# A change to a kernel

A Trainium2 kernel in raw Bass. Each change is traced through the code before it is run; then its result is given, and at the end why.

## The inputs

From the reference program:

~~~python
D_MODEL = 1024
BATCH = 1
SEQ = 512
DEPTH = 2
GRID_W = 64
CTX_LEN = 256
ROPE_THETA = 10000.0
Q_BLOCK = 128
EPS = 1e-6
CHUNK = 128
A_GROUPS = 4
A_GROUP_DIM = D_MODEL // 8
D_A = A_GROUPS * A_GROUP_DIM
B_HEADS = 8
B_KV_HEADS = 2
B_HEAD_DIM = 128
EV_A_END = 2 * D_A
EV_Q_END = EV_A_END + B_HEADS * B_HEAD_DIM
EV_K_END = EV_Q_END + B_KV_HEADS * B_HEAD_DIM
EV_IN = EV_K_END + B_KV_HEADS * B_HEAD_DIM
EV_OUT = D_A + B_HEADS * B_HEAD_DIM
D_C = D_MODEL // 2
CONV_W = 31
MLA_HEADS = 8
MLA_NOPE = 128
MLA_ROPE = 64
MLA_V = 128
Q_LORA = D_MODEL // 2
KV_LORA = D_MODEL // 4
OD_C_END = 2 * D_C
OD_Q_END = OD_C_END + Q_LORA
OD_IN = OD_Q_END + KV_LORA + MLA_ROPE
OD_OUT = D_C + MLA_HEADS * MLA_V
D_FF = 2816
FFN_CONV_W = 3
kernel_name = "hybrid_gmlp_gqa_conformer_mla_convffn_dit"
_drawn_inputs = setup_inputs
def setup_inputs(seed: int = 0) -> dict:
    key = jax.random.key(seed)
    ks = iter(jax.random.split(key, 40))
    ne, no = (DEPTH + 1) // 2, DEPTH // 2
    def nrm(shape, scale):
        return jax.random.normal(next(ks), shape, jnp.float32) * scale
    def gain(shape):
        return 1.0 + nrm(shape, 0.05)
    return dict(
        x=nrm((BATCH, SEQ, D_MODEL), 1.0),
        c=nrm((BATCH, D_MODEL), 1.0),
        ctx=nrm((BATCH, CTX_LEN, D_MODEL), 1.0),
        c_ctx=nrm((D_MODEL,), 1.0),
        mod_w=nrm((DEPTH, D_MODEL, 6 * D_MODEL), 0.5 * D_MODEL ** -0.5),
        mod_b=nrm((DEPTH, 6 * D_MODEL), 0.02),
        norm_g=gain((DEPTH, 4, D_MODEL)),
        ffn_w_in=nrm((DEPTH, D_MODEL, 2 * D_FF), D_MODEL ** -0.5),
        ffn_conv_w=nrm((DEPTH, FFN_CONV_W, D_FF), FFN_CONV_W ** -0.5),
        ffn_conv_b=nrm((DEPTH, D_FF), 0.02),
        ffn_w_out=nrm((DEPTH, D_FF, D_MODEL), D_FF ** -0.5),
        ev_w_in=nrm((ne, D_MODEL, EV_IN), D_MODEL ** -0.5),
        ev_a_ln=jnp.stack([gain((ne, D_A)), nrm((ne, D_A), 0.02)], axis=1),
        ev_w_s=nrm((ne, A_GROUPS, CHUNK, CHUNK), CHUNK ** -0.5),
        ev_b_s=1.0 + nrm((ne, A_GROUPS, CHUNK), 0.1),
        ev_qk_g=gain((ne, 2, B_HEAD_DIM)),
        ev_w_out=nrm((ne, EV_OUT, D_MODEL), EV_OUT ** -0.5),
        od_w_in=nrm((no, D_MODEL, OD_IN), D_MODEL ** -0.5),
        od_conv_w=nrm((no, CONV_W, D_C), CONV_W ** -0.5),
        od_conv_b=nrm((no, D_C), 0.02),
        od_c_ln=jnp.stack([gain((no, D_C)), nrm((no, D_C), 0.02)], axis=1),
        od_g_cq=gain((no, Q_LORA)),
        od_g_ckv=gain((no, KV_LORA)),
        od_w_uq=nrm((no, Q_LORA, MLA_HEADS * (MLA_NOPE + MLA_ROPE)), Q_LORA ** -0.5),
        od_w_ukv=nrm((no, KV_LORA, MLA_HEADS * (MLA_NOPE + MLA_V)), KV_LORA ** -0.5),
        od_w_out=nrm((no, OD_OUT, D_MODEL), OD_OUT ** -0.5),
    )
def setup_inputs(seed=0):
    import zlib
    import numpy as np
    out = dict(_drawn_inputs(seed))
    spreads = {}
    factors = {'ffn_conv_b': 7.616,
     'ev_b_s': 2.799,
     'ev_qk_g': 8.0,
     'od_conv_b': 56.976,
     'od_g_cq': 8.0,
     'od_g_ckv': 6.766,
     'od_conv_w': 3.437,
     'od_c_ln': 4.201}
    for name, (base, spread) in spreads.items():
        noise = np.random.default_rng([zlib.crc32(name.encode()), seed]).standard_normal(out[name].shape)
        drawn = base * np.exp(spread * noise) if base else spread * noise
        out[name] = jnp.asarray(drawn.astype(out[name].dtype))
    for name, factor in factors.items():
        out[name] = (out[name] * factor).astype(out[name].dtype)
    return out
~~~

## The kernel

This version passes the check below. Parts that the changes do not touch are left out, as marked.

~~~python
from contextlib import ExitStack
import numpy as np
import concourse.bass as bass
from concourse import mybir
P = 128
F32 = mybir.dt.float32
F32R = mybir.dt.float32r
ALU = mybir.AluOpType
ACT = mybir.ActivationFunctionType
AX_X = mybir.AxisListType.X
D = 1024
KD = D // P
LAT, CTX = 512, 256
TOK = LAT + CTX
LT, NT = LAT // P, TOK // P
FF = 2816
JF = FF // P
HEADS = 8
SLOT = 2048
EPS = 1e-6
KIB = 1024
# ... lines 22 to 24 left out
EVO0 = EV0 + N_EVZ
F10 = EVO0 + N_OUT
F20 = F10 + N_FF1
OD0 = F20 + N_FF2
UQ0 = OD0 + N_ODZ
UKV0 = UQ0 + N_UQ
ODO0 = UKV0 + N_UKV
F11 = ODO0 + N_OUT
F21 = F11 + N_FF1
NSLOT = F21 + N_FF2
MODG = 6 * D // 512
# ... lines 36 to 38 left out
def build(nc, x, ctx, cvec, wpack, modw, modb, normg, ffcw, rope_ev, rope_od, qkg, aln, wsT, bs,
          odcw, odcln, gcq, gckv, out):
    es = ExitStack()
    with es:
# ... lines 43 to 48 left out
        R_X, R_HT, R_A = 0, 24 * KIB, 72 * KIB
        R_RAW, R_WH, R_WL, R_MOD, R_GM, R_C = (138 * KIB, 154 * KIB, 170 * KIB, 186 * KIB, 194 * KIB, 202 * KIB)
        X = at("X", R_X, [P, NT, D])
# ... lines 52 to 54 left out
        w_hi = [at(f"w_hi{i}", R_WH + i * 8 * KIB, [P, SLOT], F32R) for i in range(2)]
        w_lo = [at(f"w_lo{i}", R_WL + i * 8 * KIB, [P, SLOT], F32R) for i in range(2)]
# ... lines 57 to 60 left out
        gmB = at("gmB", R_GM, [P, 2, D])
# ... lines 62 to 82 left out
        ssq = const("ssq", [P, 64])
        rstd = const("rstd", [P, 64])
# ... lines 85 to 90 left out
        xn = at("xn", R_A, [P, NT, D])
# ... lines 92 to 95 left out
        A_ff = at("A_ff", R_A, [P, JF, TOK])
        A_ff_lat = at("A_ff_lat", R_A, [P, JF, LAT])
        cat_ev = at("cat_ev", R_A, [P, 12, TOK])
        cat_od = at("cat_od", R_A, [P, 12, LAT])
        a_hi = [at(f"a_hi{i}", R_HT + 3 * i * KIB, [P, TOK], F32R) for i in range(2)]
        a_lo = [at(f"a_lo{i}", R_HT + (6 + 3 * i) * KIB, [P, TOK], F32R) for i in range(2)]
        O = at("O", R_HT + 12 * KIB, [P, NT, D])
# ... lines 103 to 152 left out
        PS = es.enter_context(nc.psum_tensor("PS", [P, 8, 512], F32))
# ... lines 154 to 170 left out
        OUTS = {"evo": (12, NT), "ffo0": (JF, NT), "odo": (12, LT), "ffo1": (JF, LT)}
        def adds(stage, what):
            if stage in NORMS:
                return {"tr": KD, "hi": KD, "aff": KD, "lo_odd": KD // 2, "lo_even": KD // 2}.get(what, NORMS[stage])
            kt, tiles = OUTS[stage]
            return {"diag": len(gate_chunks(tiles)), "row": len(gate_chunks(tiles)),
                    "a_hi": 2 * kt, "a_lo": 2 * kt, "a_used": 2 * kt, "acc": 2 * tiles, "ssq": 2 * tiles,
                    "o_copy": 2 * tiles}.get(what, tiles)
        def family(stage):
            return NORMS if stage in NORMS else (OUTS if stage in OUTS else None)
        def S(stage, what):
            name = {id(NORMS): "pre", id(OUTS): "out"}.get(id(family(stage)), stage)
            if (name, what) not in sems:
                sems[(name, what)] = sem(f"{name}_{what}")
            return sems[(name, what)]
        def since(stage, what):
            stages = family(stage)
            return sum(adds(other, what) for other in list(stages)[:list(stages).index(stage)])
# ... lines 189 to 199 left out
        def round_hi(act, n, i=None):
# ... lines 201 to 207 left out
            nc.scalar.activation(w_hi[r][:, :], raw_slot(n)[:, :], ACT.Copy).then_inc(wh_ready, 1)
# ... lines 209 to 213 left out
        def weights(pe, n, i=None):
            pe.wait_ge(wl_ready, (0 if i is None else i) * 2 + (n + 1))
# ... lines 216 to 224 left out
        def feature_slot(ns, n, tok, between=lambda step: None, pair=2):
            b, r = 3 * (ns % 2), n % 2
            last = None
            for mt in range(pair):
                for k in range(KD):
                    cols = slice(k * 256 + mt * P, k * 256 + mt * P + P)
# ... lines 231 to 238 left out
        def token_slot(ns, n, tiles, width, between=lambda step: None):
            b, r = 3 * (ns % 2), n % 2
            last = None
            for t in range(tiles):
                o = PS[:, b + t // 2, (t % 2) * 256:(t % 2) * 256 + width]
                for k in range(KD):
                    between(t * KD + k)
                    wc = slice(k * 256, k * 256 + width)
# ... lines 247 to 253 left out
        def w_load(sp, n, i=None):
            r, more = n % 2, (0 if i is None else i)
            if n >= N_MOD0 + 2:
                sp.wait_ge(wl_ready, more * 2 + (n - 1))
            src = wpack[n] if i is None else wpack[bass.ds(i * 2 + n, 1)].rearrange("a p c -> (a p) c")
            sp.dma_start(w_raw[r][:, :], src).then_inc(landed[r], 16)
        def m_load(sp, q, i=None, step=0):
            r, more = q % 2, (0 if i is None else i)
            if q >= 2:
                sp.wait_ge(m_used, more * step + (q - 1))
            src = modw[q] if i is None else modw[bass.ds(i * step + q, 1)].rearrange("a p c -> (a p) c")
            sp.dma_start(m_raw[r][:, :], src).then_inc(m_landed[r], 16)
        def m_round(act, q, i=None):
# ... lines 267 to 270 left out
            nc.scalar.activation(m_hi[r][:, :], m_raw[r][:, :], ACT.Copy).then_inc(m_hi_ready, 1)
# ... lines 272 to 284 left out
        def m_turn(pe, g, i=None):
            more = 0 if i is None else i
# ... lines 287 to 295 left out
        def m_rows(dve, g, i=None, bank=MODBANK):
            more = 0 if i is None else i
# ... lines 298 to 304 left out
        def m_columns(dve, g, i=None):
            more = 0 if i is None else i
            dve.wait_ge(m_sel_ready, more + (g + 1))
            layer, c0 = g // MODG, 4 * (g % MODG)
            cs = slice(c0, c0 + 4) if i is None else bass.ds(i * 4 + c0, 4)
            nc.vector.tensor_tensor(modc[:, layer, cs, :], PS[:, SELBANK, 0:8].rearrange("p (m s) -> p m s", s=2),
                                    modb_sb[:, layer, cs].unsqueeze(2).to_broadcast([P, 4, 2]), ALU.add).then_inc(m_evac, 1)
# ... lines 312 to 314 left out
        def power(pool, st, col, done="rstd", count=1):
            pool.wait_ge(S(st, "mean"), count)
            nc.gpsimd.tensor_tensor(col, col, halfneg[:, 0:col.shape[1]], ALU.pow).then_inc(S(st, done), 1)
        def prenorm_gain(dve, layer, which):
            o = 3 * which
            nc.vector.scalar_tensor_tensor(
                out=prescale[:, :, :], in0=modc[:, layer, (o + 1) * KD:(o + 2) * KD, :], scalar=1.0,
                in1=ng[:, layer, 2 * which, :].unsqueeze(2).to_broadcast([P, KD, 2]), op0=ALU.add, op1=ALU.mult)
        def pre_mean(dve, st, t):
            dve.wait_ge(S(st, "ssq"), since(st, "ssq") + t + 1)
            nc.vector.tensor_scalar(rstd[:, 8 + t:9 + t], ssq[:, 16 + t:17 + t], 1.0 / D, EPS, ALU.mult, ALU.add)\
                .then_inc(S(st, "mean"), 1)
        def pre_xn(dve, st, t):
            dve.wait_ge(S(st, "rstd"), since(st, "rstd") + t + 1)
            nc.vector.tensor_scalar(xn[:, t, :], X[:, t, :], rstd[:, 8 + t:9 + t], None, ALU.mult)\
                .then_inc(S(st, "xn"), 1)
        def prenorm_dve(dve, st, layer, which, tiles):
            o, w = 3 * which, tiles * P
            for k in range(KD):
                dve.wait_ge(S(st, "tr"), since(st, "tr") + k + 1)
                if k >= 2:
                    dve.wait_ge(S(st, "hi"), since(st, "hi") + k - 1)
                    if k % 2:
                        dve.wait_ge(S(st, "lo_odd"), since(st, "lo_odd") + k // 2)
                tmp = pre_tmp[k % 2]
                for s, (a, b) in enumerate(((0, LAT), (LAT, w))[:1 + (w > LAT)]):
                    last = nc.vector.tensor_scalar(tmp[:, a:b], pre_bank(k, s)[:, 0:b - a], prescale[:, k, s:s + 1],
                                                   modc[:, layer, o * KD + k, s:s + 1], ALU.mult, ALU.add)
                last.then_inc(S(st, "aff"), 1)
                if k % 2 == 1:
                    j = k - 1
                    dve.wait_ge(S(st, "hi"), since(st, "hi") + k)
                    nc.vector.tensor_tensor(HTl[:, j, 0:w], pre_tmp[0][:, 0:w], HTh[:, j, 0:w].bitcast(F32),
                                            ALU.subtract).then_inc(S(st, "lo_even"), 1)
                    dve.wait_ge(S(st, "lo_even"), since(st, "lo_even") + k // 2 + 1)
        def prenorm_pool(pool, st, tiles):
            w = tiles * P
            for t in range(tiles):
                pool.wait_ge(S(st, "mean"), since(st, "mean") + t + 1)
                nc.gpsimd.tensor_tensor(rstd[:, 8 + t:9 + t], rstd[:, 8 + t:9 + t], halfneg[:, 0:1], ALU.pow)\
                    .then_inc(S(st, "rstd"), 1)
            for k in range(1, KD, 2):
                pool.wait_ge(S(st, "hi"), since(st, "hi") + k + 1)
# ... lines 358 to 368 stand in the diff
            for k in range(KD):
                act.wait_ge(S(st, "aff"), since(st, "aff") + k + 1)
                nc.scalar.activation(HTh[:, k, 0:w], pre_tmp[k % 2][:, 0:w], ACT.Copy).then_inc(S(st, "hi"), 1)
        def pre_transposes(pe, st, k, tiles):
            if k == 0:
                pe.wait_ge(S(st, "xn"), since(st, "xn") + tiles)
            if k >= 2:
                pe.wait_ge(S(st, "aff"), since(st, "aff") + k - 1)
            for t in range(tiles):
                last = nc.tensor.transpose(pre_bank(k, t // LT)[:, t % LT * P:t % LT * P + P],
                                           xn[:, t, k * P:(k + 1) * P], ident[:, :])
            last.then_inc(S(st, "tr"), 1)
        def pre_step(pe, st, step, tiles):
# ... lines 382 to 384 left out
            if step < KD:
                if step % 2:
                    pe.wait_ge(S(st, "lo_odd"), since(st, "lo_odd") + step // 2 + 1)
                else:
                    pe.wait_ge(S(st, "lo_even"), since(st, "lo_even") + step // 2 + 1)
                if step + 2 < KD:
                    pre_transposes(pe, st, step + 2, tiles)
        def out_ktiles(kt):
            per = (kt + 3) // 4
            return [(h * per + k // 4, k % 4, h, k) for h in range(2) for k in range(kt)]
        OUTB = (0, 1, 2, 6, 7, 3)
        def out_pe(pe, st, n0, kt, tiles, before=None):
            if before is not None:
                pe.wait_ge(S(before, "evac"), JF - 1)
            for q, (s, j, h, k) in enumerate(out_ktiles(kt)):
                n = n0 + s
                if j == 0:
                    weights(pe, n)
                if 2 <= q < 2 + len(gate_chunks(tiles)):
                    if q == 2 and before is not None:
                        pe.wait_ge(S(before, "evac"), JF)
                    pe.wait_ge(S(st, "diag"), since(st, "diag") + q - 1)
# ... lines 407 to 429 stand in the diff
                    pe.drain().then_inc(w_used, 1)
        def part_hi(act, st, q, kt, tiles, A):
            k = q % kt
            nc.scalar.activation(a_hi[q % 2][:, 0:tiles * P], A[:, k, :], ACT.Copy).then_inc(S(st, "a_hi"), 1)
        def part_lo(dve, st, q, kt, tiles, A):
            dve.wait_ge(S(st, "a_hi"), since(st, "a_hi") + q + 1)
            nc.vector.tensor_tensor(a_lo[q % 2][:, 0:tiles * P], A[:, q % kt, :], a_hi[q % 2][:, 0:tiles * P].bitcast(F32),
                                    ALU.subtract).then_inc(S(st, "a_lo"), 1)
        def out_act(act, st, n0, kt, tiles, A, n_next, before=None):
            def squares(h):
                for t in range(tiles):
                    act.wait_ge(S(st, "acc"), since(st, "acc") + h * tiles + t + 1)
                    nc.scalar.activation(junk2[:, (t % 2) * 512:(t % 2) * 512 + 512], PS[:, OUTB[t], :], ACT.Square,
                                         accum_out=ssq[:, 2 * t + h:2 * t + h + 1]).then_inc(S(st, "ssq"), 1)
                    if t % 2:
                        act.drain()
            for q, (s, j, h, k) in enumerate(out_ktiles(kt)):
                if q >= 2:
                    act.wait_ge(S(st, "a_used"), since(st, "a_used") + q - 1)
                if q >= 2 or before is None:
                    if before is not None and q == 2:
                        act.wait_ge(S(before, "evac"), JF)
# ... lines 452 to 458 stand in the diff
                        round_hi(act, n_next)
            squares(1)
        def out_dve(dve, st, n0, kt, tiles, A, layer, which, n_next, before=None):
            gate = 3 * which + 2
            nc.vector.tensor_tensor(gmcol[:, :, :], modc[:, layer, gate * KD:(gate + 1) * KD, :],
                                    ng[:, layer, 2 * which + 1, :].unsqueeze(2).to_broadcast([P, KD, 2]), ALU.mult)
            chunks = gate_chunks(tiles)
            def gate_row(c):
                if 1 <= c <= len(chunks):
                    s, half = chunks[c - 1]
                    dve.wait_ge(S(st, "row"), since(st, "row") + c)
                    nc.vector.tensor_copy(gmB[:, s, half * 512:half * 512 + 512], PS[:, 4 + (c - 1) % 2, :])
                if 0 <= c < len(chunks):
                    s, half = chunks[c]
                    dve.drain()
                    nc.vector.tensor_tensor(
# ... lines 475 to 500 stand in the diff
                        take_lo(dve, n_next)
            if which == 0:
# ... lines 503 to 528 stand in the diff
                return []
            return list(range(q0, q0 + 8)) if ns == 1 else list(range(q0 + 8 + 4 * (ns - 2), q0 + 8 + 4 * (ns - 2) + 4))
        def ffn_pe(pe, st, n0, tok, q0, g0, norm):
            def slot(ns, i=None):
                n = n0 + ns
                weights(pe, n, i)
                if ns >= 2:
                    pe.wait_ge(S(st, "evac"), (0 if i is None else i * 2) + (ns - 1))
                grans = ffn_grans(ns, q0, i)
                places = (3, 4, 7, 8, 11, 12, 14, 15) if ns == 1 else (5, 7, 11, 13)
                def between(step):
# ... lines 540 to 543 left out
                    if q0 is not None and step == 10 and ns == 2:
# ... lines 545 to 548 left out
            with pe.Fori(0, JF // 2 - 2) as i:
                slot(2, i)
                slot(3, i)
            slot(2, JF // 2 - 2)
            slot(3, JF // 2 - 2)
        def ffn_act(act, st, layer, n0, tok, q0, after):
            def slot(u, i, last=False):
# ... lines 556 to 560 left out
                ii = 0 if i is None else i
                act.wait_ge(S(st, "tap"), ii * 2 + (u + 1))
                act.wait_ge(w_used, ii * 2 + (n0 + u + 1))
                if last:
                    after()
                nc.scalar.activation(y[:, 0:LAT], PS[:, b, :], ACT.Identity, bias=cws[u2][:, 3:4], scale=cws[u2][:, 1:2])
                if tok > LAT:
                    nc.scalar.activation(y[:, LAT:TOK], PS[:, b + 2, 0:256], ACT.Identity, bias=cws[u2][:, 3:4],
                                         scale=cws[u2][:, 1:2])
# ... lines 570 to 572 left out
                act.wait_ge(S(st, "conv"), ii * 2 + (u + 1))
# ... lines 574 to 576 left out
            with act.Fori(0, JF // 2 - 3) as i:
                slot(2, i)
                slot(3, i)
            for i in (JF // 2 - 3, JF // 2 - 2):
                slot(2, i)
                slot(3, i, i == JF // 2 - 2)
        def ffn_dve(dve, st, layer, n0, tok, A, q0, g0, after):
            def slot(u, i, last_slot=False):
                y, b, u2 = yb[u % 2], 3 * (u % 2), u % 2
                ii = 0 if i is None else i
# ... lines 587 to 589 left out
                if q0 is not None and u == 2:
                    m_columns(dve, g0, i)
                nc.vector.tensor_copy(cws[u2][:, :], cw[:, layer, bass.ds(ii * 2 + u, 1), :].rearrange("p a b -> p (a b)"))\
                    .then_inc(S(st, "tap"), 1)
                if last_slot:
                    after()
                dve.wait_ge(S(st, "mid"), ii * 2 + (u + 1))
                streams = ((0, LAT, PS[:, b, :]),) + (((LAT, TOK, PS[:, b + 2, 0:256]),) if tok > LAT else ())
                for w, dst, src in ((0, 1, 0), (2, 0, 1)):
                    for a, e, g in streams:
                        n = e - a - 1
                        last = nc.vector.scalar_tensor_tensor(
                            out=y[:, a + dst:a + dst + n], in0=g[:, src:src + n], scalar=cws[u2][:, w:w + 1],
                            in1=y[:, a + dst:a + dst + n], op0=ALU.mult, op1=ALU.add)
                    if w == 0:
                        dve.drain()
                last.then_inc(S(st, "conv"), 1)
# ... lines 607 to 627 left out
        def attn_pe(pe, st, odd, extra=lambda u: None):
# ... lines 629 to 679 left out
        def attn_act(act, st, odd, scale, extra=lambda u: None):
            U = units(odd)
            PT, Pb = (PTo, Pod) if odd else (PTe, Pe)
            def q_copy(u):
# ... lines 684 to 686 left out
                nc.scalar.activation(qTe[u % 2][:, :], PS[:, 6, 0:P], ACT.Copy).then_inc(S(st, "qT"), 1)
            def exps(u):
# ... lines 689 to 692 left out
                nc.scalar.activation(Pb[u % len(Pb)][:, 0:nk * P], ps2(2 * (u % 2), nk * P), ACT.Exp,
                                     bias=rmax[:, u % 2:u % 2 + 1], scale=scale,
                                     accum_out=rsum[:, u % 2:u % 2 + 1]).then_inc(S(st, "exp"), 1)
# ... lines 696 to 699 left out
            for u, (h, t, nk, k0) in enumerate(U):
# ... lines 701 to 705 left out
                nc.scalar.activation(PT[u % 2][:, 0:nk * P], ps2(4, nk * P), ACT.Copy).then_inc(S(st, "pT"), 1)
# ... lines 707 to 709 left out
        def attn_dve(dve, st, odd, scale, cat, extra):
            U = units(odd)
            Pb = Pod if odd else Pe
            def maxima(u):
# ... lines 714 to 719 left out
                nc.vector.tensor_scalar(m, m, -scale, None, ALU.mult).then_inc(S(st, "max"), 1)
# ... lines 721 to 733 left out
                    maxima(u + 2)
                extra(u)
                dve.wait_ge(S(st, "o"), u + 1)
                nc.vector.tensor_copy(cat[:, 4 + h, t * P:(t + 1) * P], PS[:, 7, 0:P]).then_inc(S(st, "ocopy"), 1)
        def rotate(dve, x0, x1, cs, sn, tA, tB):
            nc.vector.tensor_tensor(tA, x1, sn, ALU.mult)
            nc.vector.tensor_tensor(tB, x0, sn, ALU.mult)
            nc.vector.tensor_tensor(x0, x0, cs, ALU.mult)
            nc.vector.tensor_tensor(x1, x1, cs, ALU.mult)
            dve.drain()
            nc.vector.tensor_tensor(x0, x0, tA, ALU.subtract)
# ... lines 745 to 751 stand in the diff
        @block.sync
        def _(sp):
            for n in range(N_MOD0):
                if n == 6:
                    load_const(sp, "x", X[:, 0:LT, :], x.rearrange("(t p) d -> p t d", p=P))
                    load_const(sp, "x", X[:, LT:NT, :], ctx.rearrange("(t p) d -> p t d", p=P))
                sp.dma_start(mod_raw[n][:, :], wpack[n]).then_inc(mod_landed[n], 16)
            w_load(sp, EV0)
            w_load(sp, EV0 + 1)
            m_load(sp, 0)
            m_load(sp, 1)
            with sp.Fori(0, N_EVZ // 2) as i:
                for u in range(2):
                    w_load(sp, EV0 + 2 + u, i)
                    for r in range(8):
                        m_load(sp, 2 + 8 * u + r, i, 16)
            n = EV0 + 2 + N_EVZ
            with sp.Fori(0, (F10 + 2 - n) // 2) as i:
                for u in range(2):
                    w_load(sp, n + u, i)
            q = N_EVZ * KD + 2
            w_load(sp, F10 + 2)
            w_load(sp, F10 + 3)
            for r in range(8):
                m_load(sp, q + r)
            q += 8
            with sp.Fori(0, JF // 2 - 3) as i:
                for u in range(2):
                    w_load(sp, F10 + 4 + u, i)
                    for r in range(4):
                        m_load(sp, q + 4 * u + r, i, 8)
            n, q = F10 + JF - 2, q + 8 * (JF // 2 - 3)
            for u in range(2):
                w_load(sp, n + u)
                for r in range(4):
                    if q < NGRAN:
                        m_load(sp, q)
                    q += 1
            n += 2
            with sp.Fori(0, (NSLOT - n) // 2) as i:
                for u in range(2):
                    w_load(sp, n + u, i)
            if (NSLOT - n) % 2:
                w_load(sp, NSLOT - 1)
            for t in range(LT):
                sp.wait_ge(S("ffo1", "x"), since("ffo1", "x") + t + 1)
                sp.dma_start(out[t * P:(t + 1) * P, :], X[:, t, :]).then_inc(stored, 16)
            sp.wait_ge(stored, 16 * LT)
        @block.gpsimd
        def _(pool):
# ... lines 802 to 810 left out
            for qk, s in enumerate(QK_SLOTS):
                power(pool, "evz", rstd[:, 12 * qk:12 * qk + 12], count=qk + 1)
                pool.wait_ge(S("evz", "xn"), qk + 1)
# ... lines 814 to 823 left out
                for hh in range(2):
                    x0, x1 = pairs[hh][:, :, :, 0], pairs[hh][:, :, :, 1]
                    nc.gpsimd.tensor_tensor(x0, x0, tA[:, hh], ALU.subtract)
                    nc.gpsimd.tensor_tensor(x1, x1, tB[:, hh], ALU.add)
# ... lines 828 to 830 left out
            for c in range(NT):
                pool.wait_ge(S("gate", "bias"), c + 1)
                cc = cat_ev[:, 0:4, c * P:(c + 1) * P]
                nc.gpsimd.tensor_tensor(cc, cc, sptmp[c % 2][:, :, :], ALU.mult).then_inc(S("gate", "gated"), 1)
# ... lines 835 to 848 left out
        def _(act):
# ... lines 850 to 860 left out
            nc.scalar.activation(s4v[:, :, 0:2], sT[:, :, :], ACT.Copy).then_inc(S("init", "silu"), 1)
# ... lines 862 to 875 left out
            for s in range(N_EVZ):
# ... lines 877 to 882 left out
                if s in QK_SLOTS:
                    qk = QK_SLOTS.index(s)
                    act.wait_ge(S("evz", "copy"), s + 1)
                    for t in range(NT):
                        for hh in range(2):
                            c = 12 * qk + 2 * t + hh
                            j4 = (2 * t + hh) % 4
                            nc.scalar.activation(Zv[:, 0, j4 * P:(j4 + 1) * P], qk_head(s, hh)[:, t, :], ACT.Square,
                                                 accum_out=ssq[:, c:c + 1])
                        if t % 2:
                            act.drain()
                    act.drain().then_inc(S("evz", "ssq"), 1)
# ... lines 895 to 912 left out
            for g in range(2):
                act.wait_ge(S("gate", "ktr"), g + 1)
                nc.scalar.activation(KT[:, g, :], ps2(6, TOK), ACT.Copy).then_inc(S("gate", "kT"), 1)
# ... lines 916 to 931 left out
            for s in range(N_ODZ):
                round_hi(act, OD0 + s + 1)
                if s < 4:
                    act.wait_ge(w_used, OD0 + s + 1)
# ... lines 936 to 939 left out
                if s == 6:
# ... lines 941 to 945 left out
                    act.drain().then_inc(S("odq", "ssq"), 1)
# ... lines 947 to 951 left out
            act.drain().then_inc(S("odkv", "ssq"), 1)
            for k in range(6):
                act.wait_ge(S("odn", "aff"), k + 1)
                if k < 4:
                    nc.scalar.activation(cqh[:, k, :], ev_t[k % 2][:, 0:LAT], ACT.Copy).then_inc(S("odn", "hi"), 1)
                else:
                    nc.scalar.activation(ckh[:, k - 4, :], ev_t[k % 2][:, :], ACT.Copy).then_inc(S("odn", "hi"), 1)
# ... lines 959 to 964 left out
            def channel_norm(u):
                if u == CLN + 1:
                    for j in range(4):
                        act.wait_ge(S("cln", "cent"), j + 1)
                        nc.scalar.activation(sqs[j][:, :], cat_od[:, j, :], ACT.Square).then_inc(S("cln", "sq"), 1)
                if u == CLN + 3:
                    act.wait_ge(S("cln", "var"), 1)
                    nc.scalar.activation(nh_b[:, :], rs_b[:, :], ACT.Sqrt).then_inc(S("cln", "rstd"), 1)
                if u == CLN + 5:
                    for j in range(4):
                        act.wait_ge(S("cln", "nrm"), j + 1)
                        nc.scalar.activation(cat_od[:, j, :], cat_od[:, j, :], ACT.Silu, bias=ccln[:, j, 1:2],
                                             scale=ccln[:, j, 0:1])
# ... lines 978 to 985 left out
        def _(pe):
            pe.wait_ge(S("init", "s4"), 1)
            for n in range(N_MOD0):
# ... lines 989 to 992 left out
                for kk in range(4):
                    k, cols = 4 * r + kk, slice(kk * 512, kk * 512 + 512)
# ... lines 995 to 1004 left out
            pe.wait_ge(S("pre0", "lo_odd"), since("pre0", "lo_odd") + KD // 2)
# ... lines 1006 to 1023 left out
            for c in range(NT):
# ... lines 1025 to 1027 left out
                last.then_inc(S("gate", "sp"), 1)
# ... lines 1029 to 1054 left out
            pe.wait_ge(S("odq", "xn"), 1)
# ... lines 1056 to 1059 left out
            pe.wait_ge(S("odkv", "xn"), 1)
# ... lines 1061 to 1074 left out
            for s in range(2):
                n = UQ0 + s
                weights(pe, n)
                for hh in range(4):
# ... lines 1079 to 1081 left out
                    for k in range(4):
                        cols = slice(k * 512 + hh * P, k * 512 + (hh + 1) * P)
# ... lines 1084 to 1092 left out
            for t in range(LT):
                for k in range(4):
                    wc, tc = slice(k * 512, k * 512 + 512), slice(t * P, (t + 1) * P)
# ... lines 1096 to 1101 left out
            for s in range(2):
                n = UKV0 + s
                weights(pe, n)
                for hh in range(4):
# ... lines 1106 to 1109 left out
                    for k in range(2):
                        cols = slice(k * 1024 + hh * P, k * 1024 + (hh + 1) * P)
# ... lines 1112 to 1115 left out
                for t in range(NT):
# ... lines 1117 to 1122 left out
                    for k in range(2):
                        wc, tc = slice(k * 1024 + 512, k * 1024 + 1024), slice(t * P, (t + 1) * P)
# ... lines 1125 to 1136 left out
            def channel_sums(u):
                if u == CLN:
                    pe.wait_ge(S("cln", "conv"), 1)
                    for j in range(4):
                        last = nc.tensor.matmul(PS[:, 6, :], ones[:, :], cat_od[:, j, :], start=j == 0, stop=j == 3)
                    last.then_inc(S("cln", "sum"), 1)
                if u == CLN + 2:
                    for j in range(4):
                        pe.wait_ge(S("cln", "sq"), j + 1)
                        last = nc.tensor.matmul(PS[:, 6, :], ones[:, :], sqs[j][:, :], start=j == 0, stop=j == 3)
                    last.then_inc(S("cln", "sum2"), 1)
# ... lines 1148 to 1153 left out
        def _(dve):
# ... lines 1155 to 1175 left out
            for t in range(NT + 1):
                if t < NT:
                    pre_mean(dve, "pre0", t)
                if t:
                    pre_xn(dve, "pre0", t - 1)
# ... lines 1181 to 1186 left out
            for s in range(N_EVZ):
# ... lines 1188 to 1190 left out
                if qk is not None:
                    dve.wait_ge(S("evz", "ssq"), qk + 1)
                    nc.vector.tensor_scalar(rstd[:, 12 * qk:12 * qk + 12], ssq[:, 12 * qk:12 * qk + 12], 1.0 / P, EPS,
                                            ALU.mult, ALU.add).then_inc(S("evz", "mean"), 1)
# ... lines 1195 to 1199 left out
                if qk is not None:
                    dve.wait_ge(S("evz", "rstd"), qk + 1)
                    for t in range(NT):
                        for hh in range(2):
                            z, c = qk_head(s - 1, hh)[:, t, :], 12 * qk + 2 * t + hh
                            last = nc.vector.scalar_tensor_tensor(out=z, in0=z, scalar=rstd[:, c:c + 1],
                                                                  in1=qkgb[:, 1 if s == 1 else 0, :], op0=ALU.mult,
                                                                  op1=ALU.mult)
                    last.then_inc(S("evz", "xn"), 1)
# ... lines 1209 to 1222 left out
                if s == 8:
# ... lines 1224 to 1230 left out
                    nc.vector.tensor_scalar(lnmv[:, :, 1], lnmv[:, :, 1], 1.0, EPS, ALU.mult, ALU.add)\
                        .then_inc(S("vln", "mean"), 1)
                    dve.wait_ge(S("vln", "rstd"), 1)
# ... lines 1234 to 1238 left out
                    for op, row in ((ALU.mult, 0), (ALU.add, 1)):
                        for t in range(NT):
                            nc.vector.tensor_tensor(Zv[:, t, :], Zv[:, t, :], alnb[:, row, :], op)
                        dve.drain()
            m_columns(dve, 3 + N_EVZ)
            barrier(dve)
            for c in range(NT):
                dve.wait_ge(S("gate", "sp"), c + 1)
                if c >= 2:
                    dve.wait_ge(S("gate", "gated"), c - 1)
                nc.vector.tensor_tensor(sptmp[c % 2][:, :, :], PS[:, c, :].rearrange("p (g q) -> p g q", q=P),
                                        bsb[:, :].rearrange("p (g q) -> p g q", q=P), ALU.add)\
                    .then_inc(S("gate", "bias"), 1)
# ... lines 1252 to 1266 stand in the diff
                    for j in range(4):
                        g, w = G[:, j, tap:tap + LAT], ccw[:, j, tap:tap + 1]
                        if tap == 0:
                            nc.vector.tensor_scalar(cat_od[:, j, :], g, w, ccw[:, j, 31:32], ALU.mult, ALU.add)
                        else:
                            nc.vector.scalar_tensor_tensor(out=cat_od[:, j, :], in0=g, scalar=w, in1=cat_od[:, j, :],
                                                           op0=ALU.mult, op1=ALU.add)
                    dve.drain()
                done[0] = min(done[0] + n, 31)
            for s in range(N_ODZ):
                take_lo(dve, OD0 + s + 1)
                if s >= 4:
                    conv_taps((3, 3, 2, 1)[s - 4])
                if s == 7:
                    dve.wait_ge(S("odq", "ssq"), 1)
                    nc.vector.tensor_scalar(rstd[:, 0:LT], ssq[:, 0:LT], 1.0 / 512, EPS, ALU.mult, ALU.add)\
                        .then_inc(S("odq", "mean"), 1)
                    dve.wait_ge(S("odq", "rstd"), 1)
                    for t in range(LT):
                        last = nc.vector.tensor_scalar(zq[:, t, :], zq[:, t, :], rstd[:, t:t + 1], None, ALU.mult)
                    last.then_inc(S("odq", "xn"), 1)
                b = 3 * (s % 2)
                dve.wait_ge(w_used, OD0 + s + 1)
# ... lines 1290 to 1298 left out
                elif s < 6:
# ... lines 1300 to 1315 left out
            dve.wait_ge(S("odkv", "ssq"), 1)
            nc.vector.tensor_scalar(rstd[:, 16:16 + NT], ssq[:, 16:16 + NT], 1.0 / 256, EPS, ALU.mult, ALU.add)\
                .then_inc(S("odkv", "mean"), 1)
# ... lines 1319 to 1334 left out
            dve.wait_ge(S("odkv", "rstd"), 1)
            for t in range(NT):
                last = nc.vector.tensor_scalar(zkv[:, t, 0:256], zkv[:, t, 0:256], rstd[:, 16 + t:17 + t], None, ALU.mult)
            last.then_inc(S("odkv", "xn"), 1)
# ... lines 1339 to 1361 left out
                nc.vector.tensor_copy(QR[:, t, :], PS[:, 4 + t, :]).then_inc(S("odu", "qr"), 1)
            dve.drain()
            for s in range(2):
                take_lo(dve, UKV0 + s + 1)
                for hh in range(4):
                    q = 4 * s + hh
                    dve.wait_ge(S("odk", "kmm"), q + 1)
                    nc.vector.tensor_copy(KTn[:, q, :], ps2(2 * (q % 2), TOK)).then_inc(S("odk", "k"), 1)
                    if q in (0, 1, 2, 3):
                        zz = QR[:, q, :].rearrange("p (h i two) -> p h i two", i=32, two=2)
                        rotate(dve, zz[:, :, :, 0], zz[:, :, :, 1], csd[:, 0, q, :].unsqueeze(1).to_broadcast([P, 8, 32]),
# ... lines 1373 to 1379 stand in the diff
                    dve.wait_ge(S("odk", "vmm"), q + 1)
                    nc.vector.tensor_copy(Vod[:, t, 512 * s:512 * s + 512], PS[:, 4 + q % 4, :])\
                        .then_inc(S("odk", "v"), 1)
            for p in range(4):
                dve.wait_ge(S("odu", "rtr"), p + 1)
# ... lines 1385 to 1394 stand in the diff
                    dve.drain()
                    for j in range(4):
                        nc.vector.tensor_tensor(cat_od[:, j, :], cat_od[:, j, :], mu[:, :], ALU.subtract)\
                            .then_inc(S("cln", "cent"), 1)
                if u == CLN + 3:
                    dve.wait_ge(S("cln", "sum2"), 1)
                    nc.vector.tensor_scalar(mu[:, :], PS[:, 6, :], 1.0 / 512, EPS, ALU.mult, ALU.add)
                    dve.drain()
                    nc.vector.reciprocal(rs_b[:, :], mu[:, :]).then_inc(S("cln", "var"), 1)
                if u == CLN + 4:
                    dve.wait_ge(S("cln", "rstd"), 1)
                    nc.vector.tensor_tensor(rs_b[:, :], nh_b[:, :], nh_b[:, :], ALU.mult)
                    dve.drain()
                    nc.vector.tensor_tensor(rs_b[:, :], rs_b[:, :], mu[:, :], ALU.mult)
                    dve.drain()
                    nc.vector.tensor_scalar(rs_b[:, :], rs_b[:, :], -0.5, 1.5, ALU.mult, ALU.add)
                    dve.drain()
                    nc.vector.tensor_tensor(rs_b[:, :], rs_b[:, :], nh_b[:, :], ALU.mult)
                    dve.drain()
                    for j in range(4):
                        nc.vector.tensor_tensor(cat_od[:, j, :], cat_od[:, j, :], rs_b[:, :], ALU.mult)\
# ... lines 1416 to 1427 stand in the diff
        s = np.zeros((P, KD, 256), w.dtype)
        s[:, :, :len(cols)] = w[:, cols].reshape(KD, P, len(cols)).transpose(1, 0, 2)
        out.append(s.reshape(P, SLOT))
    return out
def _slots_out(w):
    kt = w.shape[0] // P
    per = (kt + 3) // 4
    out = []
    for h in range(2):
        t = np.zeros((per * 4, P, 512), w.dtype)
        t[:kt] = w[:, h * 512:h * 512 + 512].reshape(kt, P, 512)
        out += [t[4 * i:4 * i + 4].transpose(1, 0, 2).reshape(P, SLOT) for i in range(per)]
    return out
def _k_cols(w, cols):
    kt = w.shape[0] // P
    return w[:, cols].reshape(kt, P, len(cols)).transpose(1, 0, 2).reshape(P, SLOT)
# ... lines 1444 to 1451 left out
def kernel(x, c, ctx, c_ctx, mod_w, mod_b, norm_g, ffn_w_in, ffn_conv_w, ffn_conv_b, ffn_w_out,
# ... lines 1453 to 1456 left out
    def cols(a):
# ... lines 1458 to 1468 left out
    def ffn(layer):
        w = np.asarray(ffn_w_in[layer])
        return _slots_in(w, [np.concatenate([r(P * j, P * j + P), r(FF + P * j, FF + P * j + P)]) for j in range(JF)]) \
            + _slots_out(np.asarray(ffn_w_out[layer]))
# ... lines 1473 to 1486 left out
    arrays = dict(
        x=np.asarray(x)[0], ctx=np.asarray(ctx)[0], cvec=cvec, wpack=np.stack(slots), modw=mw[4:].reshape(NGRAN, P, 512),
        modb=cols(mod_b), normg=cols(norm_g),
        ffcw=cols(ffc).transpose(0, 1, 3, 2), rope_ev=_rope(128), rope_od=_rope(64),
# ... lines 1491 to 1493 left out
        odcw=cols(occ).transpose(0, 2, 1), odcln=cols(np.asarray(od_c_ln)[0]).transpose(0, 2, 1),
        gcq=cols(np.asarray(od_g_cq)[0]), gckv=cols(np.asarray(od_g_ckv)[0]),
# ... lines 1496 to 1499 left out
    args.append(nc.dram_tensor("out", (LAT, D), F32, kind="ExternalOutput").ap())
    build(nc, *args)
    got = _run(nc, [arrays], core_ids=[0])
    return got.results[0]["out"].reshape(1, LAT, D)
~~~

## The check

Each version is built for the chip and then run in the instruction-level simulator with its race detector on. The run must end, and the outputs must be finite and agree with the reference within bounds. A version can fail by a data race, a semaphore race, a deadlock, NaN or inf, wrong values, a read of memory that it has not written, or a refusal by the build. The simulator fills memory that was never written with NaN and refuses most reads of bytes that still belong to an earlier tile. The race detector takes semaphore waits and drains, with what follows from them, as order. Queue order serves between TensorE's matmuls and transposes, except in the row-tile case below; on another engine it does not order a compute instruction's write after an earlier compute instruction's read, whatever the distance. It also counts as data races, when nothing orders them, two engines on one PSUM bank and 32-partition quadrant, reads included; two matmuls from different row tiles of one tiling mode into one bank and quadrant; and two Pool instructions in which different Q7 cores both read or both write the same 16 partitions, the cores being counted from each operand's start partition. A wait on an engine's compute instruction covers its earlier compute instructions. Most reads of SBUF or PSUM bytes last written under another tensor's name are refused, padding included.

## Change 1, to the kernel above

~~~diff
--- before.py
+++ after.py
@@ -358,11 +358,16 @@
                 nc.gpsimd.tensor_tensor(HTl[:, k, 0:w], pre_tmp[1][:, 0:w], HTh[:, k, 0:w].bitcast(F32),
                                         ALU.subtract).then_inc(S(st, "lo_odd"), 1)
         def prenorm_squares(act, st, tiles, scratch, after=None):
-            for t in range(tiles):
-                if after is not None:
-                    act.wait_ge(S(after, "x"), since(after, "x") + t + 1)
-                nc.scalar.activation(scratch[:, :], X[:, t, :], ACT.Square, accum_out=ssq[:, 16 + t:17 + t])\
-                    .then_inc(S(st, "ssq"), 1)
+            for t in range(tiles + (0 if after is None else 2)):
+                if t < tiles:
+                    if after is not None:
+                        act.wait_ge(S(after, "x"), since(after, "x") + t + 1)
+                    nc.scalar.activation(scratch[:, :], X[:, t, :], ACT.Square, accum_out=ssq[:, 16 + t:17 + t])\
+                        .then_inc(S(st, "ssq"), 1)
+                if after is not None and t >= 2:
+                    act.wait_ge(S(st, "rstd"), since(st, "rstd") + since(st, "rstd") + t - 1)
+                    nc.scalar.activation(xn[:, t - 2, :], X[:, t - 2, :], ACT.Copy, scale=rstd[:, 6 + t:7 + t])\
+                        .then_inc(S(st, "xn"), 1)
                 act.drain()
         def prenorm_act(act, st, tiles):
             w = tiles * P
@@ -407,23 +412,27 @@
                     nc.tensor.matmul(PS[:, 4 + q % 2, :], ones[:, :], diag[:, :, :].rearrange("p a b -> p (a b)"),
                                      start=True, stop=True).then_inc(S(st, "row"), 1)
                 pe.wait_ge(S(st, "a_lo"), since(st, "a_lo") + q + 1)
+                if k == kt - 2:
+                    continue
+                both = [(q - 1, j - 1, k - 1), (q, j, k)] if k == kt - 1 else [(q, j, k)]
                 for t in range(tiles):
                     if h == 1 and k == 0:
-                        pe.wait_ge(S(st, "o_copy"), since(st, "o_copy") + t + 1)
+                        pe.wait_ge(S(st, "o_copy"), since(st, "o_copy") + since(st, "o_copy") + t + 1)
                     if q == 0 and before is not None and OUTB[t] == 7:
                         pe.wait_ge(m_evac, 2 * MODG)
                     if q == 0 and before is not None and OUTB[t] == 3:
                         pe.wait_ge(S(before, "evac"), JF)
-                    tc = slice(t * P, (t + 1) * P)
-                    wc = slice(j * 512, j * 512 + 512)
-                    ah, al = a_hi[q % 2][:, tc], a_lo[q % 2][:, tc]
-                    nc.tensor.matmul(PS[:, OUTB[t], :], ah, w_hi[n % 2][:, wc], start=k == 0, stop=False)
-                    nc.tensor.matmul(PS[:, OUTB[t], :], ah, w_lo[n % 2][:, wc], start=False, stop=False)
-                    last = nc.tensor.matmul(PS[:, OUTB[t], :], al, w_hi[n % 2][:, wc], start=False, stop=k == kt - 1)
+                    tc, o = slice(t * P, (t + 1) * P), PS[:, OUTB[t], :]
+                    for qq, jj, kk in both:
+                        wc = slice(jj * 512, jj * 512 + 512)
+                        ah, al = a_hi[qq % 2][:, tc], a_lo[qq % 2][:, tc]
+                        nc.tensor.matmul(o, ah, w_hi[n % 2][:, wc], start=kk == 0, stop=False)
+                        nc.tensor.matmul(o, ah, w_lo[n % 2][:, wc], start=False, stop=False)
+                        last = nc.tensor.matmul(o, al, w_hi[n % 2][:, wc], start=False, stop=kk == kt - 1)
                     if k == kt - 1:
                         last.then_inc(S(st, "acc"), 1)
                 if k == kt - 1:
-                    pe.drain().then_inc(S(st, "a_used"), 1)
+                    pe.drain().then_inc(S(st, "a_used"), 2)
                 else:
                     last.then_inc(S(st, "a_used"), 1)
                 if j == 3 or k == kt - 1:
@@ -452,7 +461,7 @@
                     part_hi(act, st, q, kt, tiles, A)
                 if h == 1 and k == 0:
                     squares(0)
-                if j == 2 or (k == kt - 1 and j < 2):
+                if j == 1:
                     if s + 1 < 2 * ((kt + 3) // 4):
                         round_hi(act, n0 + s + 1)
                     elif n_next is not None:
@@ -475,26 +484,25 @@
                         diag[:, :, :], ident[:, :].unsqueeze(1).to_broadcast([P, 4, P]),
                         gmcol[:, 4 * half:4 * half + 4, s:s + 1].to_broadcast([P, 4, P]), ALU.mult)\
                         .then_inc(S(st, "diag"), 1)
-            def gated(h):
-                for t in range(tiles):
-                    dve.wait_ge(S(st, "ssq"), since(st, "ssq") + h * tiles + t + 1)
-                    cols = slice(h * 512, h * 512 + 512)
-                    nc.vector.tensor_tensor(O[:, t, cols], PS[:, OUTB[t], :], gmB[:, 0 if t < LT else 1, cols], ALU.mult)\
-                        .then_inc(S(st, "o_copy"), 1)
-                    if h == 1:
-                        nc.vector.tensor_scalar(rstd[:, t:t + 1], ssq[:, 2 * t + 1:2 * t + 2], ssq[:, 2 * t:2 * t + 1],
-                                                1.0 / D, ALU.add, ALU.mult).then_inc(S(st, "mean"), 1)
-                if h == 0:
-                    part = ssq[:, 0:2 * tiles].rearrange("p (t h) -> p t h", h=2)[:, :, 0]
-                    nc.vector.tensor_scalar(part, part, EPS * D, None, ALU.add)
-                    dve.drain()
+            def gated(h, t):
+                dve.wait_ge(S(st, "ssq"), since(st, "ssq") + since(st, "ssq") + h * tiles + t + 1)
+                cols = slice(h * 512, h * 512 + 512)
+                nc.vector.tensor_tensor(O[:, t, cols], PS[:, OUTB[t], :], gmB[:, 0 if t < LT else 1, cols], ALU.mult)\
+                    .then_inc(S(st, "o_copy"), 1)
+                if h == 1:
+                    nc.vector.tensor_scalar(rstd[:, t:t + 1], ssq[:, 2 * t + 1:2 * t + 2], ssq[:, 2 * t:2 * t + 1],
+                                            1.0 / D, ALU.add, ALU.mult).then_inc(S(st, "mean"), 1)
             for q, (s, j, h, k) in enumerate(out_ktiles(kt)):
                 gate_row(q - 2)
                 if q >= 2 or before is None:
                     part_lo(dve, st, q, kt, tiles, A)
                 if h == 1 and k == 0:
-                    gated(0)
-                if j == 2 or (k == kt - 1 and j < 2):
+                    for t in range(tiles):
+                        gated(0, t)
+                    part = ssq[:, 0:2 * tiles].rearrange("p (t h) -> p t h", h=2)[:, :, 0]
+                    nc.vector.tensor_scalar(part, part, EPS * D, None, ALU.add)
+                    dve.drain()
+                if j == 1:
                     if s + 1 < 2 * ((kt + 3) // 4):
                         take_lo(dve, n0 + s + 1)
                     elif n_next is not None:
@@ -503,26 +511,26 @@
                 prenorm_gain(dve, layer, 1)
             elif layer == 0:
                 prenorm_gain(dve, 1, 0)
-            gated(1)
             dve.drain()
-            def new_x(t):
-                dve.wait_ge(S(st, "rstd"), since(st, "rstd") + t + 1)
-                nc.vector.scalar_tensor_tensor(out=X[:, t, :], in0=O[:, t, :], scalar=rstd[:, t:t + 1], in1=X[:, t, :],
-                                               op0=ALU.mult, op1=ALU.add).then_inc(S(st, "x"), 1)
-            return new_x
+            def tail(t):
+                if t < tiles:
+                    gated(1, t)
+                if 2 <= t < tiles + 2:
+                    t -= 2
+                    dve.wait_ge(S(st, "rstd"), since(st, "rstd") + since(st, "rstd") + t + 1)
+                    nc.vector.scalar_tensor_tensor(out=X[:, t, :], in0=O[:, t, :], scalar=rstd[:, t:t + 1],
+                                                   in1=X[:, t, :], op0=ALU.mult, op1=ALU.add).then_inc(S(st, "x"), 1)
+            return tail
         def out_pool(pool, st, tiles):
             for t in range(tiles):
                 pool.wait_ge(S(st, "mean"), since(st, "mean") + t + 1)
                 nc.gpsimd.tensor_tensor(rstd[:, t:t + 1], rstd[:, t:t + 1], halfneg[:, 0:1], ALU.pow)\
                     .then_inc(S(st, "rstd"), 1)
-        def out_then_norm_dve(dve, new_x, sp, layer, which, tiles):
+        def out_then_norm_dve(dve, tail, sp, layer, which, tiles):
             for t in range(tiles + 4):
-                if t < tiles:
-                    new_x(t)
-                if 2 <= t < tiles + 2:
-                    pre_mean(dve, sp, t - 2)
+                tail(t)
                 if t >= 4:
-                    pre_xn(dve, sp, t - 4)
+                    pre_mean(dve, sp, t - 4)
             prenorm_dve(dve, sp, layer, which, tiles)
         def ffn_grans(ns, q0, i=None):
             if q0 is None or ns == 0 or (isinstance(i, int) and ns + 2 * i >= 20):
@@ -745,7 +753,7 @@
             nc.vector.tensor_tensor(x1, x1, tB, ALU.add)
             dve.drain()
         block = es.enter_context(nc.Block())
-        CLN = 22
+        CLN = 25
         QK_SLOTS = (0, 2, 3, 4, 5)
         def qk_head(s, hh):
             return Kt[:, :, hh * P:hh * P + P] if s == 0 else Zq[:, :, (s - 2) * 256 + hh * P:(s - 2) * 256 + hh * P + P]
@@ -1252,15 +1260,15 @@
             barrier(dve)
             attn_dve(dve, "eva", False, P ** -0.5, cat_ev, lambda u: None)
             barrier(dve)
-            new_x = out_dve(dve, "evo", EVO0, 12, NT, cat_ev, 0, 0, F10)
-            out_then_norm_dve(dve, new_x, "pre1", 0, 1, NT)
+            tail = out_dve(dve, "evo", EVO0, 12, NT, cat_ev, 0, 0, F10)
+            out_then_norm_dve(dve, tail, "pre1", 0, 1, NT)
             const_ready(dve, "late", 5)
             def parts_0_1(st, kt, tiles, A):
                 for q in range(2):
                     part_lo(dve, st, q, kt, tiles, A)
             ffn_dve(dve, "ff0", 0, F10, TOK, A_ff, N_EVZ * KD, 4 + N_EVZ, lambda: parts_0_1("ffo0", JF, NT, A_ff))
-            new_x = out_dve(dve, "ffo0", F20, JF, NT, A_ff, 0, 1, OD0, "ff0")
-            out_then_norm_dve(dve, new_x, "pre2", 1, 0, NT)
+            tail = out_dve(dve, "ffo0", F20, JF, NT, A_ff, 0, 1, OD0, "ff0")
+            out_then_norm_dve(dve, tail, "pre2", 1, 0, NT)
             done = [0]
             def conv_taps(n):
                 for tap in range(done[0], min(done[0] + n, 31)):
@@ -1373,7 +1381,7 @@
                                csd[:, 1, q, :].unsqueeze(1).to_broadcast([P, 8, 32]),
                                rA[:, :].rearrange("p (h i) -> p h i", i=32), rB[:, :].rearrange("p (h i) -> p h i", i=32))
                         dve.drain().then_inc(S("odu", "rope"), 1)
-                    elif q in (5, 6):
+                    elif q == 6:
                         conv_taps(1)
                 for t in range(NT):
                     q = NT * s + t
@@ -1385,10 +1393,11 @@
                 nc.vector.tensor_copy(QRT[:, p, :], PS[:, p, :])
             barrier(dve)
             def conv_and_norm(u):
-                if u < CLN:
+                if u < CLN and u * 3 % 5 < 3:
                     conv_taps(1)
-                    if done[0] == 31 and u == CLN - 1:
-                        dve.drain().then_inc(S("cln", "conv"), 1)
+                if u == CLN:
+                    assert done[0] == 31
+                    dve.drain().then_inc(S("cln", "conv"), 1)
                 if u == CLN + 1:
                     dve.wait_ge(S("cln", "sum"), 1)
                     nc.vector.tensor_scalar(mu[:, :], PS[:, 6, :], 1.0 / 512, None, ALU.mult)
@@ -1416,12 +1425,12 @@
                             .then_inc(S("cln", "nrm"), 1)
             attn_dve(dve, "oda", True, 192 ** -0.5, cat_od, conv_and_norm)
             barrier(dve)
-            new_x = out_dve(dve, "odo", ODO0, 12, LT, cat_od, 1, 0, F11)
-            out_then_norm_dve(dve, new_x, "pre3", 1, 1, LT)
+            tail = out_dve(dve, "odo", ODO0, 12, LT, cat_od, 1, 0, F11)
+            out_then_norm_dve(dve, tail, "pre3", 1, 1, LT)
             ffn_dve(dve, "ff1", 1, F11, LAT, A_ff_lat, None, None, lambda: parts_0_1("ffo1", JF, LT, A_ff_lat))
-            new_x = out_dve(dve, "ffo1", F21, JF, LT, A_ff_lat, 1, 1, None, "ff1")
-            for t in range(LT):
-                new_x(t)
+            tail = out_dve(dve, "ffo1", F21, JF, LT, A_ff_lat, 1, 1, None, "ff1")
+            for t in range(LT + 2):
+                tail(t)
 def _slots_in(w, groups):
     out = []
     for cols in groups:
~~~

### Trace

1. The diff, hunk by hunk.
 - `prenorm_squares`: two extra trips when `after` is set. ACT now writes `xn[:, t-2, :]` from `X` with `scale=rstd[:, 6+t:7+t]`, waits on pre `rstd`, and increments pre `xn`.
 - `out_pe`: skips the matmuls at `k == kt - 2` and does two parts at `kt - 1`. `a_used` then rises by 2, and the `o_copy` threshold changes.
 - `out_act`: `round_hi` moves to `j == 1`.
 - `out_dve`: `gated(h, t)` handles one tile, `take_lo` moves to `j == 1`, and `tail` replaces `new_x`. The out `ssq` and out `rstd` thresholds change.
 - `out_then_norm_dve`: `pre_mean` runs at `t - 4`, and `pre_xn` is gone.
 - `CLN` goes from 22 to 25. One `conv_taps` call is dropped, tap spacing changes, and an assert is added.
 - Callers use `tail`; ffo1 runs `LT + 2` trips.

2. Paired matmuls, evo (kt = 12, tiles = 6). At q = 10 (k = 10, j = 2) PE waits `a_lo` >= 11 and continues. At q = 11, `both = [(10, 2, 10), (11, 3, 11)]`, both in slot s = 2, so `w_hi[n % 2]` is right for both. Does ACT get stuck filling `a_hi`? ACT at q = 11 waits `a_used` >= 10, which q = 0..9 supply. At q = 12 it waits 11, and the drain lifts the count from 10 to 12. The total per stage is 24 = 2 * kt, agreeing with `adds`. With kt = 22, k = 20 is j = 0 and k = 21 is j = 1 of the same slot, and `weights` runs before the `continue`. The row matmuls sit at q = 2..5, outside the skip. This closes.

3. Can `round_hi` at `j == 1` stall? In slot s, ACT asks for the other weight buffer, whose last reader is slot s - 1. PE finishes that slot with `pe.drain().then_inc(w_used, 1)` and needs nothing from ACT beyond parts already issued, apart from the `o_copy` wait at q = 12. ACT runs `squares(0)` at q = 12, before q = 13. DVE runs `gated(0, t)` at q = 12 too. The body of `round_hi` is partly left out. On the printed lines there is no cycle.

4. DVE tail, evo. `since("evo", ...)` is 0, so doubling it changes nothing there. Trip 0 runs `gated(1, 0)`, trip 2 runs `gated(1, 2)` and then the `X` update of tile 0 after out `rstd` >= 1. Is the O write ordered before the read? The O write precedes the `mean` increment on DVE. Pool waits on `mean`, and DVE waits on Pool's `rstd`; a wait on an engine's compute instruction covers its earlier compute instructions. It is ordered, so out `x` reaches 6.

5. The new ACT part, pre1. `prenorm_squares` with `after` = "evo" has trips t = 0..7. At t = 0 and t = 1 there is only the square, followed by a drain. At t = 2 comes the square, then:
 `act.wait_ge(S(st, "rstd"), since(st, "rstd") + since(st, "rstd") + t - 1)`.
 What is the threshold? `S` maps every NORMS stage to one semaphore `pre_rstd`. `since("pre1", "rstd")` is `adds("pre0", "rstd")` = `NORMS["pre0"]`. The NORMS table is left out, but `pre_mean` and `pre_xn` run over NT = 6 tiles for pre0, and the Pool wait `since(st, "mean") + t + 1` uses the same offset. So the offset is 6, and the threshold at t = 2 is 6 + 6 + 1 = 13.

6. Who raises `pre_rstd`? Only `prenorm_pool`, once per tile: 6 in pre0 and 6 in pre1. `power` is called with "evz" in the printed lines, and `S` gives that name its own semaphores. To finish pre1's xn the last trip, t = 7, would ask for 18. After all of pre1 the count is 12 at most. Could pre2 supply the 13th? ACT must pass this wait before it does anything else. Pool's pre2 `rstd` needs pre2 `mean`, which needs pre2 `ssq` from ACT. So 13 cannot arrive.

7. How far does the rest get? ACT has issued squares 0, 1 and 2 of pre1, so pre `ssq` is 6 + 3 = 9. DVE does `pre_mean(0)`, `(1)` and `(2)`, then waits for `ssq` 10 at tile 3. Pool supplies only three pre1 `rstd`, so `pre_rstd` stands at 9. PE, in `pre_transposes` for k = 0, waits for pre `xn` = 6 + 6 = 12, while pre1 has added none. ACT, DVE and PE are all held for good. The stall does not depend on timing.

8. The other doubled offsets, briefly. In ffo0 `since("ffo0", "o_copy")` is 12, so PE at h = 1, k = 0, t = 0 would want 25. The count then is at most 12 + 6 = 18. `gated` in ffo0 would wait `ssq` >= 25 when `squares(0)` has only brought it to 18. Out `rstd` would want 6 + 6 + 1 = 13 with at most 12 there. These are later dead ends of the same kind, behind pre1.

9. New operands. `scale=rstd[:, 6+t:7+t]` for tile t - 2 is column 8 + (t - 2), the column `pre_mean` and Pool fill. A `[128,1]` pointer scale is legal for an ACTIVATE, as the Trainium skill's ScalarE page says. `xn` lies over `cat_ev` at R_A. DVE's last `part_lo` read precedes its x increments, and ACT's own `part_hi` reads are followed by drains before trip 2. No data race is met before the stall.

10. The assert `done[0] == 31`. The printed calls give 3 + 3 + 2 + 1 = 9, plus 1 at q = 6, plus 15 from u = 0..24, since `u * 3 % 5 < 3` holds for u mod 5 in {0, 2, 4}. That is 25, so six more taps must come from lines left out of the DVE block around the UQ and normalisation steps. Those lines decide it, and the count cannot be completed here. If they fell short the build would stop, but nothing printed shows that. CLN + 5 = 30 still fits below the 32 units of 8 heads and 4 tiles.

11. Weighing. The wait in step 5 asks for 13 on a semaphore that cannot pass 12 and really stands at 9. It is certain on every schedule and comes first in the run, in the first norm that follows an output projection. Steps 2 to 4 and 9 show no earlier race. The ffo0 counts would stop the run again later. The only competitor is the assert of step 10, which rests on unseen lines. The forecast is that the kernel hangs in pre1, with ACT waiting on `pre_rstd`.

Verdict before the run: it deadlocks (chance of passing: 2 in 100).

### Result

The version deadlocked.

~~~text
DeadlockException: Deadlock detected!
simulate(): machine quiescent with 50 timeline(s) still parked — deadlock:
  core 0 I-12075: parked on SemWait { wait: SyncWait { sync_type: semaphore, id: 150, ant_name: Some("pre_ssq"), wait_mode: sem_ge_imm, wait_value: Some(10), wait_reg: None }, receive_overhead_ns: 7 }
  core 0 I-1770: parked on SemWait { wait: SyncWait { sync_type: semaphore, id: 128, ant_name: Some("pre_rstd"), wait_mode: sem_ge_imm, wait_value: Some(13), wait_reg: None }, receive_overhead_ns: 8 }
  core 0 I-375: parked on SemWait { wait: SyncWait { sync_type: semaphore, id: 103, ant_name: Some("wl_ready"), wait_mode: sem_ge_imm, wait_value: Some(26), wait_reg: None }, receive_overhead_ns: 0 }
[cut]
~~~

## Trying a fix

Steps 5 to 7 found it: ACT's I-1770 wants `pre_rstd` 13 where 6 + 1 = 7 is meant, and I-12075 waits for `pre_ssq` 10 behind it. The message is cut. Step 8's three doubled `since` terms are the same slip; all four need one offset.

~~~diff
--- before.py
+++ after.py
@@ -366,5 +366,5 @@
                         .then_inc(S(st, "ssq"), 1)
                 if after is not None and t >= 2:
-                    act.wait_ge(S(st, "rstd"), since(st, "rstd") + since(st, "rstd") + t - 1)
+                    act.wait_ge(S(st, "rstd"), since(st, "rstd") + t - 1)
                     nc.scalar.activation(xn[:, t - 2, :], X[:, t - 2, :], ACT.Copy, scale=rstd[:, 6 + t:7 + t])\
                         .then_inc(S(st, "xn"), 1)
@@ -418,5 +418,5 @@
                 for t in range(tiles):
                     if h == 1 and k == 0:
-                        pe.wait_ge(S(st, "o_copy"), since(st, "o_copy") + since(st, "o_copy") + t + 1)
+                        pe.wait_ge(S(st, "o_copy"), since(st, "o_copy") + t + 1)
                     if q == 0 and before is not None and OUTB[t] == 7:
                         pe.wait_ge(m_evac, 2 * MODG)
@@ -486,5 +486,5 @@
                         .then_inc(S(st, "diag"), 1)
             def gated(h, t):
-                dve.wait_ge(S(st, "ssq"), since(st, "ssq") + since(st, "ssq") + h * tiles + t + 1)
+                dve.wait_ge(S(st, "ssq"), since(st, "ssq") + h * tiles + t + 1)
                 cols = slice(h * 512, h * 512 + 512)
                 nc.vector.tensor_tensor(O[:, t, cols], PS[:, OUTB[t], :], gmB[:, 0 if t < LT else 1, cols], ALU.mult)\
@@ -518,5 +518,5 @@
                 if 2 <= t < tiles + 2:
                     t -= 2
-                    dve.wait_ge(S(st, "rstd"), since(st, "rstd") + since(st, "rstd") + t + 1)
+                    dve.wait_ge(S(st, "rstd"), since(st, "rstd") + t + 1)
                     nc.vector.scalar_tensor_tensor(out=X[:, t, :], in0=O[:, t, :], scalar=rstd[:, t:t + 1],
                                                    in1=X[:, t, :], op0=ALU.mult, op1=ALU.add).then_inc(S(st, "x"), 1)
~~~

Each wait now asks for its own stage's tile: in pre1 ACT wants 7 to 12, which Pool supplies after `pre_mean`, and the ffo0 waits become reachable. The DVE, Pool and ACT tail has no cycle. What remains is whatever the hang hid: the `cln` `conv` signal now comes at `u == CLN`, where PE also waits for it, and the order of PE's left-out lines is unseen. The assert was met, since the build reached simulation. Chance of passing: 87 in 100.

The patched version passed the check.

The run confirms that the four corrected thresholds together let the program finish with outputs within bounds; no run tested them one by one, and the patched version was not run on a chip. The patch cures the fault and adds no wait. It keeps the paired matmuls, the xn work on ACT and the tail per tile, and gives up no part of the change. The forecast's doubt over `u == CLN` rested on left-out PE lines; the run ended without a hang there.

## Why change 1 failed

The rule comes from the code: a cumulative semaphore shared by several stages needs the total of the earlier stages once, plus what the present stage has added. Before the change, the waits on `o_copy`, out `ssq` and out `rstd` each used a single `since`, and the norm's xn was written by DVE in `pre_xn`, whose wait also counted it once. In "evo" the doubling is harmless, since the offset there is 0.

A chip would hang too (not run): the Trainium skill's hang page names unsatisfiable semaphore waits as a cause.

The trace in hindsight. The forecast was right. Step 5 decided it with the threshold, and step 6 with the ceiling; step 7's stop of DVE at tile 3 is in the message as well. Step 5 took its offset from the left-out NORMS table, and the message confirms it. Step 3 rested on the left-out body of `round_hi`; the patched version ran to its end with `round_hi` at `j == 1`. Step 10 rested on left-out `conv_taps` calls. That the program reached the simulator settles it: the assert held. Step 8's later stalls in "ffo0" were never reached, and the patched version has none of them, since it removes the second `since` there too.

To carry over. When a wait is added or rewritten on a semaphore shared by several stages, compute its threshold for the second stage too and compare it with all increments that can come by then; a doubled offset is invisible in the first stage, where it is 0.
